# A change to a kernel

A Trainium2 kernel in raw Bass. Each change is traced through the code before it is run; then its result is given, and at the end why.

## The inputs

From the reference program:

~~~python
D_MODEL = 2048
BATCH = 1
SEQ = 128
DEPTH = 1
DEC_BATCH = 1
DEC_SEQ = 512
PAST_LEN = 256
GRID_W = 64
N_HEADS = 16
N_KV_HEADS = 4
HEAD_DIM = 128
Q_GROUP = N_HEADS // N_KV_HEADS
ATTN_WIDTH = N_HEADS * HEAD_DIM
KV_WIDTH = N_KV_HEADS * HEAD_DIM
WINDOW = 128
BLOCK = 128
CONV_WIDTH = D_MODEL // 2
CONV_KERNEL = 31
N_EXPERTS = 16
D_EXPERT = D_MODEL // 2
EC_FACTOR = 2
ROPE_BASE = 10000.0
EPS = 1e-6
N_MOD = 6
NEG = -1e30
SPLITS = (2 * CONV_WIDTH,
          2 * CONV_WIDTH + ATTN_WIDTH,
          2 * CONV_WIDTH + ATTN_WIDTH + KV_WIDTH,
          2 * CONV_WIDTH + ATTN_WIDTH + 2 * KV_WIDTH,
          2 * CONV_WIDTH + ATTN_WIDTH + 2 * KV_WIDTH + D_MODEL)
IN_COLS = 2 * CONV_WIDTH + ATTN_WIDTH + 2 * KV_WIDTH + 2 * D_MODEL
kernel_name = "hybrid_diffusion_conformer_swa_ec_step"
_drawn_inputs = setup_inputs
def setup_inputs(seed: int = 0) -> dict:
    key = jax.random.key(seed)
    ks = jax.random.split(key, 32)
    f32 = jnp.float32
    nrm = lambda k, shp, s: jax.random.normal(k, shp, f32) * s
    D = D_MODEL
    return {
        "x_prompt": nrm(ks[0], (BATCH, SEQ, D), 1.0),
        "x_sample": nrm(ks[1], (DEC_BATCH, DEC_SEQ, D), 1.0),
        "c": nrm(ks[2], (DEC_BATCH, D), 1.0),
        "cache_k": nrm(ks[3], (DEC_BATCH, DEPTH, PAST_LEN, N_KV_HEADS, HEAD_DIM), 1.0),
        "cache_v": nrm(ks[4], (DEC_BATCH, DEPTH, PAST_LEN, N_KV_HEADS, HEAD_DIM), 1.0),
        "c_ctx": nrm(ks[5], (D,), 1.0),
        "w_ada": nrm(ks[6], (DEPTH, D, N_MOD * D), 0.5 * D ** -0.5),
        "b_ada": nrm(ks[7], (DEPTH, N_MOD * D), 0.01),
        "norm1_g": 1.0 + nrm(ks[8], (DEPTH, D), 0.01),
        "w_in": nrm(ks[9], (DEPTH, D, IN_COLS), D ** -0.5),
        "conv_dw": nrm(ks[10], (DEPTH, CONV_KERNEL, CONV_WIDTH), CONV_KERNEL ** -0.5),
        "conv_dw_b": nrm(ks[11], (DEPTH, CONV_WIDTH), 0.01),
        "conv_ln_g": 1.0 + nrm(ks[12], (DEPTH, CONV_WIDTH), 0.01),
        "conv_ln_b": nrm(ks[13], (DEPTH, CONV_WIDTH), 0.01),
        "w_conv_out": nrm(ks[14], (DEPTH, CONV_WIDTH, D), CONV_WIDTH ** -0.5),
        "attn_sink": nrm(ks[15], (DEPTH, N_HEADS), 0.5),
        "w_attn_out": nrm(ks[16], (DEPTH, ATTN_WIDTH, D), ATTN_WIDTH ** -0.5),
        "w_out": nrm(ks[17], (DEPTH, D, D), D ** -0.5),
        "norm2_g": 1.0 + nrm(ks[18], (DEPTH, D), 0.01),
        "w_router": nrm(ks[19], (DEPTH, D, N_EXPERTS), D ** -0.5),
        "b_router": nrm(ks[20], (DEPTH, N_EXPERTS), 0.01),
        "w_exp_gate": nrm(ks[21], (DEPTH, N_EXPERTS, D, D_EXPERT), D ** -0.5),
        "w_exp_up": nrm(ks[22], (DEPTH, N_EXPERTS, D, D_EXPERT), D ** -0.5),
        "w_exp_down": nrm(ks[23], (DEPTH, N_EXPERTS, D_EXPERT, D), D_EXPERT ** -0.5),
        "final_norm_g": 1.0 + nrm(ks[24], (D,), 0.01),
    }
def setup_inputs(seed=0):
    import zlib
    import numpy as np
    out = dict(_drawn_inputs(seed))
    spreads = {}
    factors = {'cache_k': 6.151,
     'cache_v': 5.115,
     'b_ada': 4.327,
     'norm1_g': 5.971,
     'conv_dw_b': 8.0,
     'conv_ln_g': 8.0,
     'conv_ln_b': 8.0,
     'attn_sink': 8.0,
     'norm2_g': 8.0,
     'b_router': 8.0,
     'final_norm_g': 5.661}
    for name, (base, spread) in spreads.items():
        noise = np.random.default_rng([zlib.crc32(name.encode()), seed]).standard_normal(out[name].shape)
        drawn = base * np.exp(spread * noise) if base else spread * noise
        out[name] = __import__('jax').numpy.asarray(drawn.astype(out[name].dtype))
    for name, factor in factors.items():
        out[name] = (out[name] * factor).astype(out[name].dtype)
    return out
~~~

## The kernel

This version passes the check below. Parts that the changes do not touch are left out, as marked.

~~~python
import concourse.bass as bass
from concourse import mybir
from concourse.alu_op_type import AluOpType as ALU
F32 = mybir.dt.float32
F32R = mybir.dt.float32r
U32 = mybir.dt.uint32
ACT = mybir.ActivationFunctionType
AX = mybir.AxisListType.X
ds = bass.ds
D = 2048
KT = D // 128
NL = 512
NC = 128
N = NL + NC
PAST = 256
NH, NKV, HD = 16, 4, 128
GROUP = NH // NKV
CW = D // 2
CT = CW // 128
TAPS = 31
PAD = TAPS // 2
NE = 16
FT = (D // 2) // 128
CAPL, CAPC = 2 * NL // NE, 2 * NC // NE
CAP = CAPL + CAPC
# ... lines 26 to 28 left out
HALF = N // 2
ZW = PAD + NL + 2 * PAD + NC + PAD
CO = ZW - 2 * PAD
UNIT = 2048
RAW, SPL = 4, 2
A1, QN, GN, SN, TN, CN, ON = 2 * KT, 24, 16, 32, 16, 8, 16
# ... lines 35 to 40 left out
KH = KT // 2
PAIRS = (QN + GN - NKV) // 2
PLAIN = NKV // 2
FAST = PAIRS - PLAIN
FIRST = 4 * PLAIN
MM_ALL = FIRST + 7 * FAST
# ... lines 47 to 49 left out
G_O = G_C + CN
G_E = G_O + ON
CREDIT = SPL
CONDW = 62
SLOTS = CAP
PIECES = 2 * KT + 2 * FT
EU = PIECES // 2
ERING = 12
# ... lines 58 to 66 left out
    at = first + stride * k
    return at % RAW, at // RAW + i * (body * stride // RAW)
def build(nc, a, out):
    def sem(name):
        return nc.alloc_semaphore(name)
    base = 16512
    X0 = base
    R0 = X0 + 2 * KT * N * 4
    S0 = R0 + RAW * UNIT * 4
    Y0 = S0 + 2 * SPL * UNIT * 4
    Z0 = 229344
    names = {}
    def at(name, shape, dtype, offset):
        offset = (offset + 31) // 32 * 32
        names[name] = nc.alloc_sbuf_tensor_at(name, shape, dtype, offset=offset)
        size = 4
        for x in shape[1:]:
            size *= x
        assert offset + size <= Z0, (name, offset + size)
        return names[name], offset + size
# ... lines 87 to 122 left out
    nrm, _ = at("nrm", [128, 4, 8], F32, o - 2 * N * 4)
# ... lines 124 to 126 left out
    att8, _ = at("att8", [128, 8, N], F32, o)
# ... lines 128 to 156 left out
    t3s, _ = at("t3s", [128, KH, HALF], F32, R0)
    t3lo, o = at("t3lo", [128, KH, HALF], F32R, R0)
    t1hi, o = at("t1hi", [128, KH, HALF], F32R, o)
    t1s, _ = at("t1s", [128, KH, HALF], F32, o)
    t1lo, o = at("t1lo", [128, KH, HALF], F32R, o)
    t2hi, o = at("t2hi", [128, KH, HALF], F32R, o)
    t2s, _ = at("t2s", [128, KH, HALF], F32, o)
# ... lines 164 to 166 left out
    hls, _ = at("hls", [128, KT, N], F32, X0 + KT * N * 4)
    assert o <= Z0
    alo, o = at("alo", [128, CT, N], F32R, Y0)
    ahi, o = at("ahi", [128, CT, N], F32R, Y0 + CT * ZW * 4)
# ... lines 171 to 175 left out
    ls1, _ = at("ls1", [128, 672], F32, Y0 + CT * ZW * 4)
    ls2, _ = at("ls2", [128, 672], F32, Y0 + CT * ZW * 4 + 2688)
    ls3, _ = at("ls3", [128, 672], F32, Y0 + CT * ZW * 4 + 2 * 2688)
    lq, _ = at("lq", [128, 2, 672], F32, Y0 + CT * ZW * 4 + 3 * 2688)
    ON0 = Y0 + 2 * CT * N * 4 + (CT * ZW - CT * N) * 4
    gscrow, o = at("gscrow", [128, 2, D], F32, Y0)
# ... lines 182 to 186 left out
    cprod, _ = at("cprod", [128, 2, NE, KT], F32, o - N * 4)
# ... lines 188 to 190 left out
    shslot, o = at("shslot", [SLOTS, D], F32, ON0)
    g2slot, o = at("g2slot", [SLOTS, D], F32, o)
# ... lines 193 to 200 left out
    lgt, o = at("lgt", [128, 256], F32, Y0)
    lg5, o = at("lg5", [128, 5, NE], F32, o)
    sm5b, o = at("sm5b", [128, 5], F32, o)
    rs16, o = at("rs16", [128, 5, 16], F32, o)
    work, o = at("work", [16, N], F32, o)
# ... lines 206 to 211 stand in the diff
    ysl, o = at("ysl", [SLOTS, D], F32, o)
    hid, o = at("hid", [SLOTS, 512], F32, o)
# ... lines 214 to 219 stand in the diff
    ering, o = at("ering", [128, ERING, UNIT], F32, X0)
    assert o == R0 + 2 * UNIT * 4
    ehi, o = at("ehi", [128, AHEAD, UNIT], F32R, o)
# ... lines 223 to 229 stand in the diff
    ps = nc.alloc_psum_tensor("ps", [128, 2, 512], F32)
    pt = nc.alloc_psum_tensor("pt", [128, 2, 512], F32)
    def dr(name, shape):
        return nc.dram_tensor(name, shape, F32).ap()
# ... lines 234 to 236 left out
    zr_d = dr("glu_rows", [CT, 128, N])
# ... lines 238 to 241 left out
    acc_d = dr("tokens_acc", [N, D])
    z_d = dr("tokens_z", [N, ROW])
    raw_loaded = [sem(f"raw_loaded{i}") for i in range(RAW)]
    raw_freed = [sem(f"raw_freed{i}") for i in range(RAW)]
# ... lines 246 to 251 left out
    slot_loaded = [sem(f"slot_loaded{i}") for i in range(ERING)]
# ... lines 253 to 274 left out
    attn_loaded, attn_hi, attn_lo = (*q_loaded, kv_loaded, values_loaded), sem("attn_hi"), sem("attn_lo")
# ... lines 276 to 278 left out
    ln_act, ln_hi, ln_lo = sem("ln_act"), sem("ln_hi"), sem("ln_lo")
    ml_loaded = [sem("ml_loaded0"), sem("ml_loaded1")]
    mix_sum, mix_hi, mix_lo = sem("mix_sum"), sem("mix_hi"), sem("mix_lo")
# ... lines 282 to 285 left out
    rt_loaded, wrg_made, cst_sum, cst_mm = sem("rt_loaded"), sem("wrg_made"), sem("cst_sum"), sem("cst_mm")
    post_tr, post_mm, x_turned, z_turned = sem("post_tr"), sem("post_mm"), sem("x_turned"), sem("z_turned")
    acc_stored, z_stored = [sem("acc_stored0"), sem("acc_stored1")], [sem("z_stored0"), sem("z_stored1")]
    sq_mm, rstd_stored = sem("sq_mm"), sem("rstd_stored")
    lgt_made = sem("lgt_made")
    rt_pe, rt_vec, rt_act = sem("rt_pe"), sem("rt_vec"), sem("rt_act")
    ex_hi, ex_lo, ex_mm = sem("ex_hi"), sem("ex_lo"), sem("ex_mm")
    xe_loaded, xe_made = sem("xe_loaded"), sem("xe_made")
# ... lines 294 to 300 stand in the diff
    kept, zrow_stored, zt_loaded = sem("kept"), [sem("zrow_stored0"), sem("zrow_stored1")], sem("zt_loaded")
    blk_loaded, b12_loaded = slot_loaded[4:8], kept
    fin_tr, fin_act, fin_vec, fin_c = st_mm, sp_hi, sp_lo, combined
    fin_scaled, fin_sq, fin_root = s_made, e1_made, t_hi
    fin_stored = sem("fin_stored")
    passed = sem("passed")
# ... lines 307 to 312 stand in the diff
    NS = len(STEPS)
    CUT = [min(3 * k, NS) for k in range(US + 1)]
    ON_MM = CREDIT + QN + GN + SN + TN + 2 * CN
    ROLE = (0, 0, None, 2, 1, 3, 0)
# ... lines 317 to 322 left out
    def half(form, hi):
# ... lines 324 to 327 left out
    def made(form, k):
        if form[0] == "B":
            return half(form, False)[:, k, :].bitcast(F32)
        return {"T1": t1s, "T2": t2s, "T3": t3s, "T4": hls[:, 0:KH, HALF:N]}[form][:, k, :]
    def banks(v):
        return (pu[:, 3, 0:HALF], ps[:, 0, 0:HALF], ps[:, 1, 0:HALF]) if v % 2 else tuple(
            pu[:, c, 0:HALF] for c in range(3))
# ... lines 335 to 337 left out
    def sync_program(sp):
        def load(src, slot, use, first=False):
            if not first:
                sp.wait_ge(raw_freed[slot], 2 * use)
            sp.dma_start(raw[:, slot, :], src).then_inc(raw_loaded[slot], 16)
        sp.dma_start(cond[:, :, :], a["cond"]).then_inc(cond_loaded, 16)
        for c in range(4):
            sp.dma_start(xin[:, 4 * c:4 * c + 4, :], a["x"][:, 4 * c:4 * c + 4, :]).then_inc(slot_loaded[c], 16)
        for d in range(2):
            sp.dma_start(wfirst[:, d, :], a["w_in"][d]).then_inc(first_loaded[d], 16)
        for j in range(A1):
            load(a["w_ada"][ada_of(j)], *ada_use(j), first=j < RAW)
        for d in (2, 3):
            load(a["w_in"][d], *raw_use(G_Q, 1, U, 0, d))
        def load_block(u, b, at_):
            d, h = NKV + 2 * u + b // 2, b % 2
            sp.dma_start(blk[at_], a["w_in"][d][:, KH * 128 * h:KH * 128 * h + KH * 128]).then_inc(blk_loaded[at_], 16)
        sp.wait_ge(h_lo, KT)
        for u in range(PLAIN + 1):
            for n, b in enumerate((0, 2, 1, 3)):
                if u:
                    sp.wait_ge(sp_lo, 4 * (u - 1) + n + 1)
                load_block(u, b, b)
        for v in range(1, FAST):
            sp.wait_ge(sp_lo, product(v - 1, 3) + 1)
            load_block(PLAIN + v, 0, place(v, 0))
            sp.wait_ge(sp_lo, product(v - 1, 4) + 1)
            sp.wait_ge(s_made, 4 * v)
            load_block(PLAIN + v, 2, place(v, 2))
            sp.wait_ge(sp_lo, product(v - 1, 5) + 1)
            load_block(PLAIN + v, 3, 3)
            sp.wait_ge(sp_lo, product(v - 1, 6) + 1)
            load_block(PLAIN + v, 1, place(v, 1))
        sp.wait_ge(st_mm, product(FAST - 1, 2) + 1)
        for i in range(SN // US):
            for k in range(US):
                slot, use = raw_use(G_S, 3, US, i, k)
                load(a["w_in"][i * US + (QN + GN + k)], slot, use)
                for b in range(2):
                    at_ = G_S + 3 * k + 1 + b
                    if i == 0 and k == 0 and b == 1:
                        sp.wait_ge(st_mm, product(FAST - 1, 3) + 1)
                    load(a["w_ada"][i * (2 * US) + (A1 + 2 * k + b)], at_ % RAW, at_ // RAW + i * (3 * US // RAW))
        for name, first, n in (("w_attn_out", G_T, TN), ("w_conv_out", G_C, CN), ("w_out", G_O, ON)):
            with sp.Fori(0, n // U) as i:
                for k in range(U):
                    load(a[name][i * U + k], *raw_use(first, 1, U, i, k))
        def expert_unit(e, j):
            sp.dma_start(ering[:, (j + LEAD) % ERING, :],
                         a["w_experts"][e * EU + j]).then_inc(slot_loaded[(j + LEAD) % ERING], 16)
        for j in range(EU):
            if j < ERING - LEAD:
                sp.wait_ge(raw_freed[j], 2 * ((G_E + RAW - 1 - j) // RAW))
            if j == ERING - LEAD:
                sp.wait_ge(dense_mm, ON_MM + ON)
            if j == ERING:
                sp.wait_ge(xe_loaded, 16)
            if j >= ERING:
                sp.wait_ge(ex_lo, j - ERING + 1)
            expert_unit(0, j)
        with sp.Fori(1, NE) as e:
            for j in range(EU):
# ... lines 400 to 417 stand in the diff
        pool.memset(ident[:, :], 0.0).then_inc(const_made, 1)
        pool.memset(ones[:, :], 1.0 / D).then_inc(const_made, 1)
        pool.memset(condw[:, :, :], 0.0).then_inc(const_made, 1)
# ... lines 421 to 449 left out
        for n, src in enumerate((hhi, hlo)):
# ... lines 451 to 490 left out
        for m in range(CT):
            if m == CT - 1:
                pool.wait_ge(st_mm, product(FAST - 1, 4) + 1)
                pool.wait_ge(sp_lo, product(FAST - 1, 5) + 1)
                pool.wait_ge(s_made, 4 * FAST)
                load_keys(0)
                load_values(0)
                pool.wait_ge(st_mm, product(FAST - 1, 5) + 1)
# ... lines 499 to 505 left out
        for b in range(2):
            pool.wait_ge(zrow_stored[b], 16 * (CT // 2))
# ... lines 508 to 516 left out
        for m in range(KT // 2):
            if m >= 4:
                pool.wait_ge(attn_lo, 2 * (m - 3))
# ... lines 520 to 523 left out
        pool.wait_ge(attn_lo, KT)
# ... lines 525 to 545 left out
        pool.dma_start(wr[:, :, :], a["w_router"]).then_inc(rt_loaded, 16)
# ... lines 547 to 549 left out
        pool.wait_ge(mix_lo, KT)
        pool.dma_start(brow[:, :], a["b_router"].rearrange("e o -> (e o)").partition_broadcast(128)).then_inc(rt_loaded, 16)
        for dst, first in ((shslot, 0), (g2slot, 64)):
            for s, p0, p1 in ((0, 0, CAPL), (1, CAPL, SLOTS)):
# ... lines 554 to 556 left out
        for t in range(ON):
            cols = slice(128 * t, 128 * t + 128)
            if t + 3 < ON:
# ... lines 560 to 563 left out
            pool.dma_start(acc_d[:, cols].rearrange(tok, p=128), xst[:, t % 2, :, :]).then_inc(acc_stored[t % 2], 16)
            pool.wait_ge(z_turned, t + 1)
            pool.dma_start(z_d[:, cols].rearrange(tok, p=128), zst[:, t % 2, :, :]).then_inc(z_stored[t % 2], 16)
        pool.wait_ge(rt_vec, RV_RSTD)
        pool.dma_start(z_d[:, D:ROW].rearrange(tok, p=128), rs16[:, :, :]).then_inc(rstd_stored, 16)
        def gather(e):
            pool.indirect_dma_start(xe[:, :], None, z_d[:, :],
                                    bass.IndirectOffsetOnAxis(ap=idx_all[:, e:e + 1], axis=0)).then_inc(xe_loaded, 16)
        def scatter(e):
            pool.indirect_dma_start(acc_d[:, :], bass.IndirectOffsetOnAxis(ap=idx_all[:, e:e + 1], axis=0), ysl[:, :],
                                    None, compute_op=ALU.add).then_inc(y_added, 16)
        for b in range(2):
            pool.wait_ge(z_stored[b], 16 * (ON // 2))
            pool.wait_ge(acc_stored[b], 16 * (ON // 2))
# ... lines 578 to 583 stand in the diff
                gather(e + 1)
            if e:
                pool.wait_ge(y_added, 16 * e)
            pool.sem_inc(y_free, 1)
# ... lines 588 to 601 stand in the diff
    RV_TOP = RV_AFF + 3 * (CAPL // 8) - 1 + 3 * (CAPC // 8) - 1 + 2
    RV_END = RV_TOP + 2
    def tensor_program(pe):
        def ada_unit(slot, use, u, bank, read=None):
            pe.wait_ge(raw_loaded[slot], 16 * (use + 1))
# ... lines 607 to 618 left out
        def dense(d, p, dk, pk, hi, lo, k0, k1, off, kts):
            for kt in range(k0, k1):
                w = off + kt * 128
                for c in range(2):
                    o = pu[:, 2 * pk + c, 0:HALF]
                    cols = slice(c * HALF, c * HALF + HALF)
                    nc.tensor.matmul(o, whi[:, dk, w:w + 128], hi[:, kt, cols], start=kt == 0, stop=False)
                    nc.tensor.matmul(o, whi[:, dk, w:w + 128], lo[:, kt, cols], start=False, stop=False)
                    last = nc.tensor.matmul(o, wlo[:, dk, w:w + 128], hi[:, kt, cols], start=False,
# ... lines 628 to 788 left out
        def opening(c, k0, k1):
            for at_ in range(k0, k1):
# ... lines 791 to 793 left out
                w, cols, o = slice(128 * kt, 128 * kt + 128), slice(c * HALF, c * HALF + HALF), pu[:, c, 0:HALF]
# ... lines 795 to 799 left out
        for i in range(SN // US):
            for k in range(US):
# ... lines 802 to 810 left out
                if i == 0 and k == 0:
                    opening(0, 0, KH)
                    pe.wait_ge(combined, 5 * FAST)
# ... lines 814 to 845 left out
        for t in range(TN):
            d = D_T + t
            dense_start(d, d)
            for kt in range(KT):
                if t == 0:
                    pe.wait_ge(attn_hi, kt + 1)
                    pe.wait_ge(attn_lo, kt + 1)
# ... lines 853 to 863 left out
        pe.wait_ge(ln_hi, CT)
        pe.wait_ge(ln_lo, CT)
# ... lines 866 to 871 left out
        pe.wait_ge(mix_lo, KT)
        def post(t):
# ... lines 874 to 880 left out
            last.then_inc(post_tr, 1)
# ... lines 882 to 899 left out
        pe.wait_ge(res_sum, ON)
# ... lines 901 to 906 left out
        last = nc.tensor.matmul(pu[:, 0, 128:160], lgt[:, 128:256], ident[:, 0:32], start=False, stop=True,
                                skip_group_check=True)
        last.then_inc(rt_pe, 1)
        pe.wait_ge(x_turned, ON)
        pe.wait_ge(z_turned, ON)
# ... lines 912 to 916 left out
        nc.tensor.transpose(pt[0:SLOTS, 0, 0:NE], vals[:, :], ident[0:16, 0:16])
        nc.tensor.transpose(pt[0:SLOTS, 0, NE:2 * NE], idxf[:, :], ident[0:16, 0:16]).then_inc(rt_pe, 1)
        def slots_turn(g, made, turn, bank):
            pe.wait_ge(xe_made, made)
            pe.wait_ge(psu_lo, turn + 1)
            for k in range(4):
                c = 128 * (4 * g + k)
                last = nc.tensor.transpose(ps[:, bank, SLOTS * k:SLOTS * k + SLOTS], xe[:, c:c + 128],
                                           ident[0:SLOTS, 0:SLOTS])
            last.then_inc(psu_mm, 1)
        def hid_turn(made, turn, bank):
            pe.wait_ge(hid_done, made)
            pe.wait_ge(psu_lo, turn + 1)
            for k in range(4):
                last = nc.tensor.transpose(ps[:, bank, SLOTS * k:SLOTS * k + SLOTS], hid[:, 128 * k:128 * k + 128],
                                           ident[0:SLOTS, 0:SLOTS])
            last.then_inc(psu_mm, 1)
        def expert(e, following):
            for j in range(EU):
                if j in (0, 8):
                    pe.wait_ge(y_made, 2 * e + (j // 8 + 1))
# ... lines 938 to 944 left out
                for b in range(2):
                    k = 2 * (j % 8 if h < 2 else j % 4) + b
                    hi, lo = (xhi[:, k, :], xlo[:, k, :]) if h < 2 else (hthi[:, k, :], htlo[:, k, :])
                    for left, ring in ((hi, ehi), (hi, elo), (lo, ehi)):
                        for c in range(2):
                            w = 1024 * b + 512 * c
                            last = nc.tensor.matmul(pu[0:SLOTS, 2 * (h % 2) + c, :], left, ring[:, j % AHEAD, w:w + 512],
# ... lines 952 to 958 left out
                if following and 18 <= j < 22:
                    slots_turn(j - 18, 4 * e + (j - 18 + 5), TURNS * e + (j - 12), j % 2)
        for g in range(4):
            slots_turn(g, g + 1, g, g % 2)
# ... lines 963 to 970 stand in the diff
                for k in range(4):
                    c = 128 * (4 * h + k)
                    last = nc.tensor.transpose(pu[:, h, 128 * k:128 * k + 128], fin[:, q, c:c + 128], ident[:, :])
                last.then_inc(fin_tr, 1)
    def scalar_program(act):
        def split_hi(slot, use, d, dk):
            act.wait_ge(raw_loaded[slot], 16 * (use + 1))
# ... lines 978 to 989 left out
        for kt in range(KT):
            act.wait_ge(slot_loaded[kt // 4], 16)
            if kt >= 2:
                act.wait_ge(sq_summed, kt - 1)
            nc.scalar.activation((t2 if kt % 2 else t3)[:, :], xin[:, kt, :], ACT.Square).then_inc(sq_made, 1)
# ... lines 995 to 1020 left out
        def v_out(d):
# ... lines 1022 to 1025 left out
            nc.scalar.copy(vst[:, :].rearrange("p (c n) -> p c n", c=2),
                           pu[:, 2 * (d % 2):2 * (d % 2) + 2, 0:HALF]).then_inc(v_read, 1)
# ... lines 1028 to 1047 left out
        def form_hi(form, k):
            act.wait_ge(t_made, KH * FORMS.index(form) + k + 1)
            nc.scalar.copy(half(form, True)[:, k, :], made(form, k)).then_inc(t_hi, 1)
# ... lines 1051 to 1126 left out
        act.wait_ge(st_mm, product(FAST - 1, 1) + 1)
        split_hi(*raw_use(G_S, 3, US, 0, 0), QN + GN, 0)
        sigmoid(CT - 1)
        def softmax(i, n):
# ... lines 1131 to 1135 left out
            if j < 4:
                nc.scalar.activation(pe_[:, 0:w], sm[:, 0:w], ACT.Exp, bias=nm[:, 0:1], scale=SCALE,
                                     accum_out=dn[:, 0:1])
                nc.scalar.activation(dn[:, 1:2], sinks[:, head], ACT.Exp, bias=nm[:, 0:1])
                nc.scalar.activation(pe_[:, w:w + PAST], ps[:, 1, 0:PAST], ACT.Exp, bias=nm[:, 0:1], scale=SCALE,
                                     accum_out=dn[:, 2:3]).then_inc(att_exp, 1)
            else:
                nc.scalar.activation(pe_[:, 0:NC], ps[:, 0, 0:NC], ACT.Exp, bias=nm[:, 0:1], scale=SCALE,
                                     accum_out=dn[:, 0:1])
# ... lines 1145 to 1160 left out
        def stage_s(i):
# ... lines 1162 to 1164 left out
            for k in range(US):
# ... lines 1166 to 1170 left out
                for x in range(parts):
# ... lines 1172 to 1181 left out
                    if x == parts - 1:
# ... lines 1183 to 1186 left out
                        nc.scalar.activation(th[:, k % 2, :].rearrange("p (c n) -> p c n", c=2),
                                             pu[:, 2 * (k % 2):2 * (k % 2) + 2, 0:HALF], ACT.Tanh,
                                             scale=0.5).then_inc(th_ready, 1)
# ... lines 1190 to 1202 left out
        def ln_squares():
            for m in range(CT):
# ... lines 1205 to 1207 left out
                nc.scalar.activation(lq[:, m % 2, 0:CO], zt[:, m, 0:CO], ACT.Square).then_inc(ln_sq, 1)
# ... lines 1209 to 1211 left out
        def ln_swish():
            act.wait_ge(ln_c, LN_RSTD)
            for m in range(CT):
                act.wait_ge(ln_c, LN_RSTD + m + 1)
                if m >= 2:
                    act.wait_ge(ln_lo, m - 1)
                row = lt2 if m % 2 else lt1
                for c0, z0, w in ((0, 0, NL), (NL, NL + 2 * PAD, NC)):
                    last = nc.scalar.activation(row[:, c0:c0 + w], zt[:, m, z0:z0 + w], ACT.Silu,
                                                scale=convp[:, 1, m:m + 1], bias=convp[:, 2, m:m + 1])
                last.then_inc(ln_act, 1)
                act.wait_ge(ln_act, m + 1)
                if m == 0:
                    act.wait_ge(ln_c, LN_RSTD + CT)
# ... lines 1226 to 1247 left out
        def tokens_out(t):
            act.wait_ge(post_tr, t + 1)
# ... lines 1250 to 1252 left out
        for t in range(ON):
# ... lines 1254 to 1258 left out
            nc.scalar.activation(sq[:, :], xres[:, t % 3, :], ACT.Square).then_inc(res_sq, 1)
            finish_split(t, D_T + TN + CN, G_O, None, ON)
        tokens_out(ON - 1)
        act.wait_ge(post_mm, ON)
# ... lines 1263 to 1270 left out
        def unit_hi(e, j):
            slot = (j + LEAD) % ERING
            act.wait_ge(slot_loaded[slot], 32 * e + (16 * (j // ERING + 1) + used_slot(slot)))
            nc.scalar.copy(ehi[:, j % AHEAD, :], ering[:, slot, :]).then_inc(ex_hi, 1)
        def turned_hi(dst, turn, bank):
            act.wait_ge(psu_mm, turn + 1)
            nc.scalar.copy(dst, ps[:, bank, 0:4 * SLOTS].rearrange("p (k s) -> p k s", k=4)).then_inc(psu_hi, 1)
        def silu(e, h):
            act.wait_ge(ex_mm, e * EU + 8 * (h + 1))
            nc.scalar.activation(hid[:, :], pu[0:SLOTS, 2 * h, :], ACT.Silu).then_inc(hid_silu, 1)
        act.wait_ge(dense_mm, ON_MM + ON)
# ... lines 1282 to 1285 left out
        def expert(e, following):
            for j in range(EU):
# ... lines 1288 to 1291 left out
                if following or j + AHEAD < EU:
# ... lines 1293 to 1296 left out
                if following and 18 <= j < 22:
                    g = j - 18
                    turned_hi(xhi[:, 4 * g:4 * g + 4, :], TURNS * e + (6 + g), g % 2)
        def tile_root(g):
            act.wait_ge(fin_c, 5 * FAST + 7 * g + 3)
            q0, q1 = FIN[g]
            nc.scalar.activation(fst[:, 2, q0:q1], fst[:, 4, q0:q1], ACT.Sqrt).then_inc(fin_root, 1)
        with act.Fori(0, NE - 1) as e:
# ... lines 1305 to 1325 stand in the diff
        D_C = QN + GN + SN + TN
        if isinstance(d, int):
            prev = d - SPL
            if prev < D_C:
# ... lines 1330 to 1334 left out
    LN_R = 1 + CT + 2
    LN_RSTD = LN_R + 4
    ln_sum2 = sem("ln_sum2")
    def vector_program(vec):
# ... lines 1339 to 1358 left out
        def add_bias(turned, rows, bank, n):
            vec.wait_ge(ada_turned, turned)
            nc.vector.tensor_tensor(mod[:, rows, :], bank[:, 128:128 + 2 * n].rearrange("p (a c) -> p a c", c=2),
                                    bada[:, rows].unsqueeze(2).to_broadcast([128, n, 2]), ALU.add).then_inc(mod_ready, 1)
# ... lines 1363 to 1380 left out
        nc.vector.tensor_tensor(t2[:, :].rearrange("p (q n) -> p q n", q=5), ident[:, :].unsqueeze(1).to_broadcast(t5),
                                root.unsqueeze(2).to_broadcast(t5), ALU.mult).then_inc(norm_t, 1)
# ... lines 1383 to 1547 left out
        for v in range(FAST):
# ... lines 1549 to 1595 left out
            else:
                vec.wait_ge(glu_z, CT - 1)
# ... lines 1598 to 1601 left out
        vec.wait_ge(st_mm, product(FAST - 1, 3) + 1)
# ... lines 1603 to 1605 left out
        vec.wait_ge(glu_z, CT)
        vec.sem_inc(psum_free[1], SKIP // 2)
        ztf = zt[:, :, :].rearrange("p m c -> p (m c)")
        def maxima(i, n):
# ... lines 1610 to 1615 left out
            if j < 4:
# ... lines 1617 to 1620 left out
                nc.vector.tensor_tensor_reduce(out=sm[:, 0:w], in0=ps[:, 0, 0:w], in1=mask[:, m0:m0 + w], scale=1.0,
                                               scalar=mx[:, 0:1], op0=ALU.add, op1=ALU.max,
                                               accum_out=mx[:, 1:2]).then_inc(att_v, 1)
# ... lines 1624 to 1659 left out
        def conv_rows():
            for b in range(2):
                vec.wait_ge(zrow_stored[b], 16 * (CT // 2))
# ... lines 1663 to 1708 left out
        for m in range(KT):
            vec.wait_ge(attn_hi, m + 1)
            nc.vector.tensor_tensor(hlo[:, m, :], att8[:, m % 8, :], hhi[:, m, :].bitcast(F32),
                                    ALU.subtract).then_inc(attn_lo, 1)
# ... lines 1713 to 1727 left out
        def ln_mean():
            vec.wait_ge(conv_done, TAPS * CT + 1)
# ... lines 1730 to 1760 left out
        def ln_low():
            for m in range(CT):
                vec.wait_ge(ln_hi, m + 1)
                row = lt2 if m % 2 else lt1
                nc.vector.tensor_tensor(alo[:, m, :], row[:, 0:N], ahi[:, m, :].bitcast(F32),
                                        ALU.subtract).then_inc(ln_lo, 1)
        vec.wait_ge(attn_lo, KT)
# ... lines 1768 to 1787 left out
        for m in range(KT):
# ... lines 1789 to 1802 left out
            nc.vector.tensor_tensor(hlo[:, m, :], row, hhi[:, m, :].bitcast(F32), ALU.subtract).then_inc(mix_lo, 1)
# ... lines 1804 to 1810 left out
        def tokens_z(t):
# ... lines 1812 to 1816 left out
            cols = slice(128 * t, 128 * t + 128)
# ... lines 1818 to 1821 left out
        for t in range(ON):
# ... lines 1823 to 1837 left out
            if t == 0:
                vec.wait_ge(rt_loaded, 32)
# ... lines 1840 to 1861 left out
        vec.wait_ge(post_mm, ON)
# ... lines 1863 to 1866 left out
        tokens_z(ON - 1)
# ... lines 1868 to 1882 left out
        rt(nc.vector.tensor_copy(rs16[:, :, :], root.unsqueeze(2).to_broadcast(b5)))
        assert rv[0] == RV_RSTD
        vec.wait_ge(rt_pe, 1)
        rt(nc.vector.tensor_tensor(lg5[:, :, :], pu[:, 0, 0:160].rearrange("p (t e) -> p t e", e=32)[:, :, 0:NE],
                                   root.unsqueeze(2).to_broadcast(b5), ALU.mult))
        rt(nc.vector.tensor_tensor(lg5[:, :, :], lg5[:, :, :], cst[:, :, :], ALU.add))
        rt(nc.vector.tensor_reduce(sm5b[:, :], lg5[:, :, :], AX, ALU.max))
        rt(nc.vector.tensor_tensor(lg5[:, :, :], lg5[:, :, :], sm5b[:, :].unsqueeze(2).to_broadcast(b5), ALU.subtract))
# ... lines 1891 to 1894 left out
        rt(nc.vector.tensor_tensor(lg5[:, :, :], lg5[:, :, :], sm5b[:, :].unsqueeze(2).to_broadcast(b5), ALU.mult))
        assert rv[0] == RV_AFF
        vec.wait_ge(rt_pe, 2)
        for src, w0, w1, s0, cap in ((ps[0:16, 0, :], 0, NL, 0, CAPL), (ps[0:16, 1, 0:NC], NL, N, CAPL, CAPC)):
            for r in range(cap // 8):
                s8 = slice(s0 + 8 * r, s0 + 8 * r + 8)
# ... lines 1901 to 1906 left out
        rt(nc.vector.tensor_scalar(idxf[:, CAPL:SLOTS], idxu[:, CAPL:SLOTS], float(NL), None, ALU.add))
        assert rv[0] == RV_TOP, (rv, RV_TOP)
        vec.wait_ge(rt_pe, 3)
        rt(nc.vector.tensor_copy(gate_all[:, :], pt[0:SLOTS, 0, 0:NE]))
        rt(nc.vector.tensor_copy(idx_all[:, :], pt[0:SLOTS, 0, NE:2 * NE]))
# ... lines 1912 to 1917 stand in the diff
            nc.vector.tensor_tensor(elo[:, j % AHEAD, :], ering[:, slot, :], ehi[:, j % AHEAD, :].bitcast(F32),
                                    ALU.subtract).then_inc(ex_lo, 1)
        def turned_lo(dst, hi, turn, bank):
            vec.wait_ge(psu_hi, turn + 1)
            nc.vector.tensor_tensor(dst, ps[:, bank, 0:4 * SLOTS].rearrange("p (k s) -> p k s", k=4), hi.bitcast(F32),
                                    ALU.subtract).then_inc(psu_lo, 1)
        def modulate(e, g):
            vec.wait_ge(xe_loaded, 16 * (e + 1) if isinstance(e, int) else e * 16 + 16)
            cols = slice(512 * g, 512 * g + 512)
            nc.vector.scalar_tensor_tensor(out=xe[:, cols], in0=xe[:, cols], scalar=xe[:, D:D + 1], in1=shslot[:, cols],
                                           op0=ALU.mult, op1=ALU.add).then_inc(xe_made, 1)
        def gated(e, h):
            vec.wait_ge(hid_silu, 2 * e + (h + 1))
            gate = gate_all[:, e:e + 1] if isinstance(e, int) else gate_all[:, ds(e, 1)]
            nc.vector.scalar_tensor_tensor(out=hid[:, :], in0=pu[0:SLOTS, 2 * h + 1, :], scalar=gate, in1=hid[:, :],
                                           op0=ALU.mult, op1=ALU.mult).then_inc(hid_done, 1)
        def slots_y(e, h):
# ... lines 1935 to 1937 left out
            cols = slice(1024 * h, 1024 * h + 1024)
            nc.vector.tensor_tensor(ysl[:, cols].rearrange(c2, c=2), pu[0:SLOTS, 2 * h:2 * h + 2, :],
                                    g2slot[:, cols].rearrange(c2, c=2), ALU.mult).then_inc(y_made, 1)
# ... lines 1941 to 1948 left out
        def expert(e, following):
            for j in range(EU):
# ... lines 1951 to 1954 left out
                if following or j + AHEAD < EU:
                    unit_lo(e, j + AHEAD)
                if j == 10:
                    turned_lo(htlo[:, 0:4, :], hthi[:, 0:4, :], TURNS * e + 4, 0)
                if following and 11 <= j < 15:
                    modulate(e + 1, j - 11)
# ... lines 1961 to 1966 stand in the diff
            expert(e, True)
        expert(NE - 1, False)
        fc = [0]
        def fc_link(ins):
            fc[0] += 1
            ins.then_inc(fin_c, 1)
            vec.wait_ge(fin_c, 5 * FAST + fc[0])
# ... lines 1974 to 1980 stand in the diff
            vec.wait_ge(fin_root, 4 * KH + g + 1)
            fc_link(nc.vector.tensor_tensor(inv, root, root, ALU.mult))
            fc_link(nc.vector.tensor_tensor(inv, inv, ms, ALU.mult))
            fc_link(nc.vector.tensor_scalar(inv, inv, -0.5, 1.5, ALU.mult, ALU.add))
            fc_link(nc.vector.tensor_tensor(root, root, inv, ALU.mult))
# ... lines 1986 to 2000 stand in the diff
    with nc.Block() as block:
        @block.sync
        def _(sp):
            sync_program(sp)
        @block.gpsimd
        def _(pool):
            pool_program(pool)
        @block.tensor
        def _(pe):
            tensor_program(pe)
        @block.scalar
        def _(act):
            scalar_program(act)
        @block.vector
        def _(vec):
            vector_program(vec)
def laid_out(x):
# ... lines 2018 to 2027 left out
    tok = np.concatenate([w["x_sample"][0], w["x_prompt"][0]], axis=0)
    o = {}
    o["x"] = f(tok.reshape(N, KT, 128).transpose(2, 1, 0))
    o["cond"] = f(np.stack([per_channel(w["c"][0]), per_channel(w["c_ctx"])], axis=2))
    o["w_ada"] = blocks(w["w_ada"][0])
    o["b_ada"] = per_channel(w["b_ada"][0])
    o["norms"] = f(np.stack([np.repeat(per_channel(g)[:, :, None], 2, axis=2)
                             for g in (w["norm1_g"][0], w["norm2_g"][0], w["final_norm_g"])], axis=1))
    win = blocks(w["w_in"][0])
    glu = 2 * CT
    q0, k0, v0, ga0 = glu, glu + NH, glu + NH + NKV, glu + NH + 2 * NKV
    order = [*range(v0, v0 + NKV), *range(k0, k0 + NKV), *range(q0, q0 + NH)]
    for m in range(CT):
        order += [CT + m, m]
    order += list(range(ga0, ga0 + 2 * KT))
    o["w_in"] = f(win[order])
    o["taps"] = f(w["conv_dw"][0].T.reshape(CT, 128, TAPS).transpose(1, 0, 2))
    o["convp"] = f(np.stack([per_channel(w[n][0]) for n in ("conv_dw_b", "conv_ln_g", "conv_ln_b")], axis=1))
# ... lines 2046 to 2105 left out
~~~

## The check

Each version is built for the chip and then run in the instruction-level simulator with its race detector on. The run must end, and the outputs must be finite and agree with the reference within bounds. A version can fail by a data race, a semaphore race, a deadlock, NaN or inf, wrong values, a read of memory that it has not written, or a refusal by the build. The simulator fills memory that was never written with NaN and refuses most reads of bytes that still belong to an earlier tile.

## Change 1, to the kernel above

~~~diff
--- before.py
+++ after.py
@@ -206,6 +206,10 @@
     vals, o = at("vals", [16, SLOTS], F32, o)
     idxu, o = at("idxu", [16, SLOTS], U32, o)
     idxf, o = at("idxf", [16, SLOTS], F32, o)
+    steps64, _ = at("steps64", [128, 64], F32, Y0)
+    hot_at, _ = at("hot_at", [SLOTS, 10], F32, Y0 + 256)
+    hot_id, _ = at("hot_id", [SLOTS, 1], F32, Y0 + 256 + 64)
+    hot, _ = at("hot", [SLOTS, N], F32, o - 2 * SLOTS * 4 - SLOTS * 4 - N * 4)
     gate_all, o = at("gate_all", [SLOTS, NE], F32, o)
     idx_all, o = at("idx_all", [SLOTS, NE], U32, o)
     xe, o = at("xe", [SLOTS, ROW], F32, o)
@@ -214,6 +218,7 @@
     xhi, o = at("xhi", [128, KT, SLOTS], F32R, o)
     xlo, o = at("xlo", [128, KT, SLOTS], F32R, o)
     fsq, _ = at("fsq", [128, 2, 1024], F32, o - 2 * KT * SLOTS * 4)
+    fsv, _ = at("fsv", [128, 2, 1024], F32, X0 + 10 * UNIT * 4)
     hthi, o = at("hthi", [128, FT, SLOTS], F32R, o)
     htlo, o = at("htlo", [128, FT, SLOTS], F32R, o)
     assert o <= ON0, (o, ON0)
@@ -223,7 +228,7 @@
     elo, o = at("elo", [128, AHEAD, UNIT], F32R, o)
     assert o <= Y0, (o, Y0)
     fin, o = at("fin", [128, 5, D], F32, X0)
-    fout, o = at("fout", [128, 5, KT, 128], F32, o)
+    fout, o = at("fout", [128, KT, N], F32, o)
     fst, o = at("fst", [128, 5, 8], F32, o)
     assert o <= R0 + 2 * UNIT * 4
     pu = nc.alloc_psum_tensor("pu", [128, 4, 512], F32)
@@ -294,7 +299,8 @@
     psu_mm, psu_hi, psu_lo = sem("psu_mm"), sem("psu_hi"), sem("psu_lo")
     hid_silu, hid_done = sem("hid_silu"), sem("hid_done")
     y_made, y_free, y_added = sem("y_made"), sem("y_free"), sem("y_added")
-    y_last = [sem("y_last0"), sem("y_last1")]
+    y_last, fin_scaledp = sem("y_last"), sem("fin_scaledp")
+    hot_made, last_mm, last_sum, fin_sqv = attn_lo, post_tr, mix_lo, ln_lo
     st_mm, sp_hi, sp_lo = sem("st_mm"), sem("sp_hi"), sem("sp_lo")
     s_made, e1_made, combined = sem("s_made"), sem("e1_made"), sem("combined")
     t_made, t_hi, t_lo = sem("t_made"), sem("t_hi"), sem("t_lo")
@@ -307,6 +313,8 @@
     SEGS = [(0, 0, 0, HALF), (HALF, 1, 0, NL - HALF), (NL, 1, NL - HALF, HALF)]
     def used_slot(n):
         return 16 if n < 4 else 16 * PAIRS if n < 8 else 0
+    def base_landed(q):
+        return (slot_loaded[10], 32 * NE + 16) if q == 4 else (raw_loaded[q], 16 * ((G_E + RAW - 1 - q) // RAW) + 16)
     def att_steps():
         return [(h, j) for h in range(GROUP) for j in range(NL // 128 + 1)]
     STEPS = att_steps()
@@ -400,18 +408,23 @@
                 sp.wait_ge(ex_lo, e * EU + (j - ERING + 1))
                 expert_unit(e, j)
         sp.wait_ge(ex_lo, NE * EU - 5)
-        for h in range(2):
-            sp.wait_ge(y_last[h], 16)
+        for h in (1, 0):
+            if h:
+                sp.wait_ge(y_added, 16 * (NE - 1))
+            else:
+                sp.wait_ge(y_last, 16)
             cols = slice(1024 * h, 1024 * h + 1024)
             for q in range(5):
-                sp.dma_start(fin[:, q, cols], acc_d[128 * q:128 * q + 128, cols]).then_inc(slot_loaded[5 * h + q], 16)
-        for q in range(5):
+                landed = slot_loaded[q] if h else slot_loaded[10] if q == 4 else raw_loaded[q]
+                sp.dma_start(fin[:, q, cols], acc_d[128 * q:128 * q + 128, cols]).then_inc(landed, 16)
+        for q0, q1 in ((0, 1), (1, 3), (3, 5)):
             for h in range(2):
-                sp.wait_ge(fin_vec, MM_ALL + 2 * q + h + 1)
-                sp.wait_ge(fin_act, MM_ALL + 2 * q + h + 1)
-                sp.dma_start(out["y"][8 * h:8 * h + 8, :, 128 * q:128 * q + 128].rearrange("k p n -> p k n"),
-                             fout[:, q, 8 * h:8 * h + 8, :]).then_inc(fin_stored, 16)
-        sp.wait_ge(fin_stored, 16 * 10)
+                sp.wait_ge(fin_vec, MM_ALL + 2 * (q1 - 1) + h + 1)
+                sp.wait_ge(fin_act, MM_ALL + 2 * (q1 - 1) + h + 1)
+                toks = slice(128 * q0, 128 * q1)
+                sp.dma_start(out["y"][8 * h:8 * h + 8, :, toks].rearrange("k p n -> p k n"),
+                             fout[:, 8 * h:8 * h + 8, toks]).then_inc(fin_stored, 16)
+        sp.wait_ge(fin_stored, 16 * 6)
     def pool_program(pool):
         def settle():
             pool.sem_inc(passed, 1)
@@ -578,6 +591,7 @@
         pool.wait_ge(rstd_stored, 16)
         pool.wait_ge(rt_vec, RV_END)
         gather(0)
+        pool.dma_start(steps64[:, :], a["iota"]).then_inc(rt_loaded, 16)
         for e in range(NE):
             if e + 1 < NE:
                 pool.wait_ge(psu_mm, 4 + TURNS * e)
@@ -588,14 +602,17 @@
             if e + 1 < NE:
                 pool.wait_ge(y_made, 2 * e + 4)
                 scatter(e)
-        for h in range(2):
-            pool.wait_ge(y_made, 2 * NE + 1 + h)
-            pool.indirect_dma_start(acc_d[:, :], bass.IndirectOffsetOnAxis(ap=idx_all[:, NE - 1:NE], axis=0),
-                                    ysl[:, 1024 * h:1024 * h + 1024], None, element_offset=1024 * h,
-                                    compute_op=ALU.add).then_inc(y_last[h], 16)
+        pool.wait_ge(y_made, 2 * NE + 1)
+        pool.indirect_dma_start(acc_d[:, :], bass.IndirectOffsetOnAxis(ap=idx_all[:, NE - 1:NE], axis=0),
+                                ysl[:, 0:1024], None, element_offset=0, compute_op=ALU.add).then_inc(y_last, 16)
+        pool.wait_ge(fin_c, 5 * FAST + 14)
+        for q in (2, 4):
+            nc.gpsimd.tensor_scalar(fin[:, q, :], fin[:, q, :], fst[:, 2, q:q + 1], None,
+                                    ALU.mult).then_inc(fin_scaledp, 1)
         pool.wait_ge(vx_stored, 16 * NKV)
         pool.wait_ge(rope_stored, 16 * (2 * NKV + NH))
     FIN = ((0, 1), (1, 5))
+    SQ_ACT = ((1, 0), (1, 1), (0, 0), (1, 2), (0, 1), (1, 3), (0, 2), (1, 4))
     RV_RSTD = 7
     RV_LOGITS = 11
     RV_AFF = 14
@@ -963,8 +980,21 @@
         with pe.Fori(0, NE - 1) as e:
             expert(e, True)
         expert(NE - 1, False)
+        pe.wait_ge(hot_made, KT + 4)
+        pe.wait_ge(y_made, 2 * NE + 2)
         for q in range(5):
-            pe.wait_ge(fin_scaled, 4 * FAST + q + 1)
+            if q >= 2:
+                pe.wait_ge(last_sum, KT + q - 1)
+            for c in range(2):
+                last = nc.tensor.matmul(pu[:, 2 * (q % 2) + c, :], hot[:, 128 * q:128 * q + 128],
+                                        ysl[:, 1024 + 512 * c:1536 + 512 * c], start=True, stop=True)
+            last.then_inc(last_mm, 1)
+        pe.wait_ge(last_sum, KT + 5)
+        for q in range(5):
+            if q in (2, 4):
+                pe.wait_ge(fin_scaledp, q // 2)
+            else:
+                pe.wait_ge(fin_scaled, 4 * FAST + (q + 3) // 2)
             for h in range(4):
                 if q:
                     pe.wait_ge(fin_vec if h % 2 else fin_act, MM_ALL + 2 * (q - 1) + h // 2 + 1)
@@ -1305,21 +1335,23 @@
             expert(e, True)
         expert(NE - 1, False)
         nc.scalar.activation(fst[:, 4, 7:8], ones[:, 0:1], ACT.Sqrt)
-        for h in range(2):
-            for q in range(5):
-                act.wait_ge(slot_loaded[5 * h + q], 32 * NE + 16 + used_slot(5 * h + q))
-                if 5 * h + q >= 2:
-                    act.wait_ge(fin_sq, FAST + 5 * h + q - 1)
-                nc.scalar.activation(fsq[:, (5 * h + q) % 2, :], fin[:, q, 1024 * h:1024 * h + 1024], ACT.Square,
-                                     accum_out=fst[:, h, q:q + 1]).then_inc(fin_sq, 1)
-                if h == 1 and q == 2:
-                    tile_root(0)
+        for n, (h, q) in enumerate(SQ_ACT):
+            if h:
+                act.wait_ge(last_sum, KT + q + 1)
+            else:
+                act.wait_ge(*base_landed(q))
+            if n >= 2:
+                act.wait_ge(fin_sq, FAST + n - 1)
+            nc.scalar.activation(fsq[:, n % 2, :], fin[:, q, 1024 * h:1024 * h + 1024], ACT.Square,
+                                 accum_out=fst[:, h, q:q + 1]).then_inc(fin_sq, 1)
+            if n == 5:
+                tile_root(0)
         tile_root(1)
         for q in range(5):
             for h in (0, 2):
                 act.wait_ge(fin_tr, MM_ALL + 4 * q + h + 1)
                 for k in range(4):
-                    last = nc.scalar.activation(fout[:, q, 4 * h + k, :], pu[:, h, 128 * k:128 * k + 128], ACT.Identity,
+                    last = nc.scalar.activation(fout[:, 4 * h + k, 128 * q:128 * q + 128], pu[:, h, 128 * k:128 * k + 128], ACT.Identity,
                                                 scale=norms[:, 2, 4 * h + k, 0:1])
                 last.then_inc(fin_act, 1)
     def d_done(d):
@@ -1912,6 +1944,18 @@
         assert rv[0] == RV_END, (rv, RV_END)
         vec.sem_inc(psu_lo, 2)
         vec.sem_inc(y_made, 2)
+        def one_hot():
+            vec.wait_ge(rt_loaded, 48)
+            nc.vector.tensor_copy(hot_id[:, :], idx_all[:, NE - 1:NE]).then_inc(hot_made, 1)
+            nc.vector.tensor_scalar(hot_at[:, :], steps64[0:SLOTS, 0:10], -64.0, 65.0, ALU.mult,
+                                    ALU.add).then_inc(hot_made, 1)
+            vec.wait_ge(hot_made, KT + 2)
+            nc.vector.tensor_scalar(hot_at[:, :], hot_at[:, :], hot_id[:, :], None, ALU.add).then_inc(hot_made, 1)
+            vec.wait_ge(hot_made, KT + 3)
+            nc.vector.tensor_tensor(hot[:, :].rearrange("p (c n) -> p c n", c=10),
+                                    steps64[0:SLOTS, :].unsqueeze(1).to_broadcast([SLOTS, 10, 64]),
+                                    hot_at[:, :].unsqueeze(2).to_broadcast([SLOTS, 10, 64]),
+                                    ALU.is_equal).then_inc(hot_made, 1)
         def unit_lo(e, j):
             vec.wait_ge(ex_hi, e * EU + (j + 1))
             slot = (j + LEAD) % ERING
@@ -1961,6 +2005,8 @@
                 if following and 18 <= j < 22:
                     g = j - 18
                     turned_lo(xlo[:, 4 * g:4 * g + 4, :], xhi[:, 4 * g:4 * g + 4, :], TURNS * e + (6 + g), g % 2)
+                if not following and j == 12:
+                    one_hot()
                 if j in (19, 23):
                     slots_y(e, (j - 19) // 4)
         with vec.Fori(0, NE - 1) as e:
@@ -1974,7 +2020,9 @@
         def tile_rstd(g):
             q0, q1 = FIN[g]
             s0, s1, root, ms, inv = (fst[:, n, q0:q1] for n in range(5))
-            vec.wait_ge(fin_sq, FAST + 5 + q1)
+            vec.wait_ge(fin_sq, FAST + (8 if g else 3))
+            if g:
+                vec.wait_ge(fin_sqv, CT + 2)
             fc_link(nc.vector.tensor_tensor(ms, s0, s1, ALU.add))
             fc_link(nc.vector.tensor_scalar(ms, ms, 1.0 / D, EPS, ALU.mult, ALU.add))
             fc_link(nc.vector.reciprocal(inv, ms))
@@ -1986,15 +2034,31 @@
         def channels_out(q):
             for h in (1, 3):
                 vec.wait_ge(fin_tr, MM_ALL + 4 * q + h + 1)
-                nc.vector.tensor_tensor(fout[:, q, 4 * h:4 * h + 4, :],
+                nc.vector.tensor_tensor(fout[:, 4 * h:4 * h + 4, 128 * q:128 * q + 128],
                                         pu[:, h, :].rearrange("p (k n) -> p k n", k=4),
                                         norms[:, 2, 4 * h:4 * h + 4, 0:1].to_broadcast([128, 4, 128]),
                                         ALU.mult).then_inc(fin_vec, 1)
+        def last_added(q):
+            vec.wait_ge(last_mm, ON + q + 1)
+            vec.wait_ge(slot_loaded[q], 32 * NE + 16 + used_slot(q))
+            half = fin[:, q, 1024:2048].rearrange("p (c n) -> p c n", c=2)
+            nc.vector.tensor_tensor(half, half, pu[:, 2 * (q % 2):2 * (q % 2) + 2, :], ALU.add).then_inc(last_sum, 1)
+        def squares(q):
+            vec.wait_ge(*base_landed(q))
+            nc.vector.tensor_tensor_reduce(out=fsv[:, q - 3, :], in0=fin[:, q, 0:1024], in1=fin[:, q, 0:1024], scale=1.0,
+                                           scalar=0.0, op0=ALU.mult, op1=ALU.add,
+                                           accum_out=fst[:, 0, q:q + 1]).then_inc(fin_sqv, 1)
         for q in range(5):
-            if q < 2:
+            last_added(q)
+        tile_rstd(0)
+        for q in (3, 4):
+            squares(q)
+        for q in range(5):
+            if q == 1:
                 tile_rstd(q)
-            nc.vector.tensor_scalar(fin[:, q, :], fin[:, q, :], fst[:, 2, q:q + 1], None,
-                                    ALU.mult).then_inc(fin_scaled, 1)
+            if q not in (2, 4):
+                nc.vector.tensor_scalar(fin[:, q, :], fin[:, q, :], fst[:, 2, q:q + 1], None,
+                                        ALU.mult).then_inc(fin_scaled, 1)
             if q:
                 channels_out(q - 1)
         channels_out(4)
~~~

### Trace

1. Hunks in order.
 - Buffers: steps64, hot_at and hot_id go at Y0, Y0+256 and Y0+320; hot goes before gate_all. fsv is [128, 2, 1024] at X0 + 10*UNIT*4. fout becomes [128, KT, N].
 - Semaphores: y_last becomes one, fin_scaledp is new, and hot_made, last_mm, last_sum and fin_sqv are aliases of attn_lo, post_tr, mix_lo and ln_lo. base_landed(q) is a helper.
 - Sync: loads half 1 of fin first after y_added 16*15, half 0 after y_last; stores in six DMAs.
 - Pool: loads steps64, scatters only half 0 of the last expert, scales tiles 2 and 4.
 - SQ_ACT: the list of eight squares left to ScalarE.
 - PE: ten one-hot matmuls into pu, then transposes with new waits.
 - ScalarE: squares by SQ_ACT, roots, new fout index.
 - VectorE: one_hot, last_added, squares, reordered tile_rstd and scaling.

2. Does hot collide with live bytes? SLOTS = CAP = 64 + 16 = 80, so vals, idxu and idxf take 320 bytes each, and o - 3*320 - 2560 is the start of `work` [16, N]. hot covers the same 2560 bytes on 80 partitions. work is last used in the router rounds on VectorE, before RV_TOP; one_hot comes much later on the same engine, after the `rt` chain and `rt_pe` 3. No live reader is printed.

3. Does the steps64 DMA overwrite lgt while PE reads it? lgt takes Y0 to Y0+1024. Pool issues the load after `pool.wait_ge(rt_vec, RV_END)`, and VectorE gets there only past `vec.wait_ge(rt_pe, 3)`, whereas the printed lgt matmul increments rt_pe the first time. Ordered. hot_at ends at Y0+296 and hot_id starts at Y0+320, so these two are apart.

4. Is the one-hot right? hot_at[c] = 65 - 64*iota[c] + id. With iota counting from 1, column c gives id + 1 - 64c, equal to steps64[j] = j+1 exactly when id = 64c + j. The values of a["iota"] stand in left-out lines. The three dependent steps have waits: `hot_made` KT+2 after two increments, KT+3 after the third, and PE waits for KT+4. rt_loaded 48 is two printed loads plus this one.

5. Matmul operands: hot[:, 128q:128q+128] and ysl[:, 1024+512c...] are SBUF F32 on 80 partitions; the output is one 512-word bank. First trip q=0 writes pu banks 0, 1; q=1 banks 2, 3; q=2 returns to 0, 1 after `last_sum` KT+1, which is last_added(0). The last, q=4, waits KT+3, last_added(2). Before q=0, y_made 2*NE+2 = 34 = 2 + 2*16 means both slots_y of the last expert have read pu. Transposes begin after KT+5. Ordered.

6. DRAM: half 1 is loaded after y_added 240, i.e. 15 scatters of 16, and the last scatter goes to columns 0..1023 only. Disjoint columns; half 0 waits for y_last. Slots: raw lies at R0 = X0 + 81920, and the two units of ering at R0 take the first j, so LEAD is 10 (`if j < ERING - LEAD: raw_freed[j]`, R0 being slot 10). Units 19..23 then lie in slots 5..9, and fin covers slots 0..4, so `ex_lo` NE*EU-5 suffices for the fin loads.

7. Where is fsv against its neighbours? UNIT = 2048, so fsv starts at X0 + 10*8192 = X0 + 81920 and is 8192 bytes long. What else is there? fin is 5*2048*4 = 40960 bytes from X0. fout is KT*N*4 = 16*640*4 = 40960 bytes, ending at X0 + 81920. `fst, o = at("fst", [128, 5, 8], F32, o)` therefore starts at X0 + 81920, with 160 bytes. All these are multiples of 32, so no rounding moves either. fsv[:, 0, 0:40] is exactly fst[:, :, :]. `at` asserts only the end against Z0, so the overlap is not refused there.

8. Who writes and reads these bytes? squares(3) has q-3 = 0: `out=fsv[:, q - 3, :]` writes floats 0..1023, covering all of fst. Float index h*8+q holds ScalarE's sums fst[:, h, q]; floats 16..20 hold the roots. squares(4) writes floats 1024..2047 and leaves fst alone apart from its accumulator.

9. Is squares(3) ordered with ScalarE's accumulator writes? VectorE passes before it: last_added(0..4), then tile_rstd(0), whose waits are `fin_sq` FAST+3 and `fin_root` 4*KH+1, and base_landed(3). ScalarE issues n = 0..5, i.e. (1,0), (1,1), (0,0), (1,2), (0,1), (1,3), then tile_root(0), then (0,2), (1,4). tile_root(0) itself waits fin_c for VectorE's third link, and fin_root comes back after n=5 has been issued. The final two, (0,2) writing float 2 and (1,4) writing float 12, have waits on base_landed(2), last_sum KT+5 and fin_sq only. None names fin_sqv, and nothing VectorE waits on before squares(3) follows these two. VectorE's write of floats 2 and 12 is unordered with ScalarE's write of them. That is a race on SBUF words.

10. Even with one fixed order, what do the values become? tile_rstd(0) leaves the root of tile 0 in fst[:, 2, 0], float 16. squares(3) then stores fin[:, 3, 16] squared there. Scaling of tile 0 reads `fst[:, 2, q:q + 1]` afterwards, so tile 0 is multiplied by a squared activation. The sums fst[:, 1, 1..3] and fst[:, 0, 1] that tile_rstd(1) reads are destroyed likewise. The output would be wrong on every order.

11. Remaining places. Pool waits `fin_c` 5*FAST+14, which is both tile_rstd chains if each has seven links (three before the root, four after), and reads fst after them. PE takes fin_scaled 4*FAST + (q+3)//2: q=0 gives 1, q=1 gives 2, q=3 gives 3, matching three VectorE scalings; pool's counts are 1 and 2 for tiles 2 and 4. Stores: after q1-1 = 0, 2, 4 the counts MM_ALL+2*(q1-1)+h+1 match two evacuations per tile on each engine.

12. Weighing. The one fault is fsv laid over fst. It produces an unordered pair of writes, VectorE's squares(3) against ScalarE's accumulator outputs (0,2) and (1,4), and also certain corruption of the tile 0 root. The race is met during the run, before outputs are compared, so the forecast is a data race.

Verdict before the run: it fails with a data race (chance of passing: 4 in 100).

### Result

The version failed with a data race.

~~~text
RaceCondition: Single-core race (core 0)
WRITE(fsv_168) without proper synchronization with prior op WRITE(fst_176) which is Activation instruction #1392, but this WRITE is only synchronized with Activation instructions through #1391.
Prior Instruction I-19589 : ACT Activation wait:S[e1_made]>=21 out=[dt.float32@fsq_167_set:[[2048, 128], [1, 1024]], dt.float32@fst_176_set+2:[[40, 128], [1, 1]]] in=[dt.float32@fin_174_set+4096:[[10240, 128], [1, 1024]], 0, 1, 0] func=ActivationFunctionType.Square  update:S[e1_made]++1
Current Instruction I-23971 : DVE TENSOR_TENSOR_REDUCE wait:S[raw_loaded3]>=688 out=[dt.float32@fsv_168_set:[[2048, 128], [1, 1024]], dt.float32@fst_176_set+3:[[40, 128], [1, 1]]] in=[dt.float32@fin_174_set+6144:[[10240, 128], [1, 1024]], dt.float32@fin_174_set+6144:[[10240, 128], [1, 1024]], 0, 1] isa_opcode=174 verify=True op_name=TENSOR_TENSOR_REDUCE rd1_en=True subdim=0 shape=CustomDveShape.TTSS imm2=0.0 row=2 perf_max=0 stateful=False 
~~~

## Trying a fix

Steps 7 and 9 found this: WRITE(fst_176), ScalarE's e1_made sum at element 2, is SQ_ACT's (0, 2); WRITE(fsv_168) is `squares(3)`. A repair must separate the buffers, because added waits would leave step 10's corruption. The ring's last slot, X0 + 11*UNIT*4, holds exactly fsv's 8192 bytes.

~~~diff
--- before.py
+++ after.py
@@ -219,5 +219,5 @@
     xlo, o = at("xlo", [128, KT, SLOTS], F32R, o)
     fsq, _ = at("fsq", [128, 2, 1024], F32, o - 2 * KT * SLOTS * 4)
-    fsv, _ = at("fsv", [128, 2, 1024], F32, X0 + 10 * UNIT * 4)
+    fsv, _ = at("fsv", [128, 2, 1024], F32, X0 + 11 * UNIT * 4)
     hthi, o = at("hthi", [128, FT, SLOTS], F32R, o)
     htlo, o = at("htlo", [128, FT, SLOTS], F32R, o)
~~~

fsv now spans X0+90112 to X0+98304: above fst, which ends at X0+82080, and ending where ehi begins. With LEAD likely 10, the last unit in slot 11 is j = 13; VectorE's own `unit_lo`, after its `ex_hi` wait, precedes squares(3). Sync's `ex_lo` wait before the fin loads, for which `last_added` waits on VectorE, covers that unit, so both engines have then finished with it. The remaining risks are a fault hidden by the early stop, above all the iota values and the aliased semaphores; the printed counts agree, so a pass is likely. Chance of passing: 88 in 100.

The patched version passed the check.

The run confirms that moving `fsv` to the ring's last slot clears the race and that the values agree; the patched version was not run on a chip. It cures the fault: the two buffers no longer share bytes, no wait is added, and no overlap of work or part of the change is given up. The forecast called LEAD = 10 likely; the value itself stands in left-out lines.

## Why change 1 failed

The rule is the message's: two engines' writes to the same bytes need a synchronised order. For writes by ScalarE and VectorE, as here, separate SBUF bytes need none.

Before the change there was no `fsv`; `fst` followed `fout` through `o`, and no printed buffer in use at that point lay over it.

A chip would be harmed by the code itself (not run): on VectorE's own order `tile_rstd(0)` stores the tile 0 root, then `squares(3)` overwrites it before the scaling reads it.

The trace in hindsight. The forecast was right. Steps 7 to 9 decided it and hold: the equal starts, then the (0,2) accumulator left unordered with `squares(3)`. The (1,4) pair is likely too, but the run stopped before naming it. Step 4 rested on the unseen values of `a["iota"]`, step 6 inferred LEAD = 10, whose value stands in left-out lines, from printed waits and offsets, and step 2 judged `work` from partly unseen router lines; the pass of the patched version agrees with their conclusions in the simulator, though it does not print those lines. Step 10's corrupted root and sums come from the same overlap; the failing run stopped before it compared values, and the patched version has no such overlap.

To carry over. When a change places a scratch buffer at a hand-computed offset beside buffers chained through `o`, add up each chained neighbour's start and end in bytes, because an `at` that asserts only the upper limit does not refuse an overlap.
